# Tail of the expert stage: gate applied per slot, split float32r scatter for the last two expert pairs, and output stores on another queue

A Trainium2 kernel in Tile, reviewed for correctness before it was run.

## The reference

~~~python
import jax
import jax.numpy as jnp
from jax import lax
import numpy as np
D_MODEL = 1024
BATCH = 1
SEQ = 256
DEPTH = 1
CHUNK = 64
MIX_WIDTH = D_MODEL
GLA_HEADS = 4
GLA_DV = (MIX_WIDTH // 2) // GLA_HEADS
GLA_DK = GLA_DV // 2
GLA_GATE_RANK = 16
GLA_GATE_NORM = 16.0
RET_HEADS = 4
RET_DV = (MIX_WIDTH // 2) // RET_HEADS
RET_DK = RET_DV // 2
ROPE_BASE = 10000.0
N_EXPERTS = 32
TOP_K = 4
D_FF = D_MODEL
SWIGLU_ALPHA = 1.702
SWIGLU_LIMIT = 7.0
MOE_BLOCK = 256
LN_EPS = 1e-5
MAX_STREAM_OFFSET = 4096
DEEPNORM_ALPHA = (2.0 * DEPTH) ** 0.25
DEEPNORM_BETA = (8.0 * DEPTH) ** -0.25
PROJ_SIZES = (GLA_HEADS * GLA_DK, GLA_HEADS * GLA_DK, GLA_HEADS * GLA_DV, GLA_HEADS * GLA_DV, GLA_GATE_RANK,
              RET_HEADS * RET_DK, RET_HEADS * RET_DK, RET_HEADS * RET_DV, RET_HEADS * RET_DV)
PROJ_WIDTH = sum(PROJ_SIZES)
VALUE_BLOCKS = (2, 7)
kernel_name = 'hybrid_gla_retention_moe_deepnorm'
def layer_norm(x, g, b):
    xf = x.astype(jnp.float32)
    mu = jnp.mean(xf, -1, keepdims=True)
    var = jnp.mean(jnp.square(xf - mu), -1, keepdims=True)
    y = (xf - mu) * lax.rsqrt(var + LN_EPS) * g.astype(jnp.float32) + b.astype(jnp.float32)
    return y.astype(x.dtype)
def split_cols(t, sizes):
    idx = np.cumsum(sizes)[:-1].tolist()
    return jnp.split(t, idx, axis=-1)
def rotary(t, positions):
    half = t.shape[-1] // 2
    inv_freq = 1.0 / (ROPE_BASE ** jnp.linspace(0.0, 1.0, half, dtype=jnp.float32))
    ang = positions.astype(jnp.float32)[:, :, None, None] * inv_freq
    cos, sin = jnp.cos(ang), jnp.sin(ang)
    t1, t2 = t[..., :half], t[..., half:]
    return jnp.concatenate([t1 * cos - t2 * sin, t1 * sin + t2 * cos], axis=-1)
def chunk_decay_linear_attention(q, k, v, log_a):
    bsz, seq, heads, dk = q.shape
    dv = v.shape[-1]
    n = seq // CHUNK
    q = q.reshape(bsz, n, CHUNK, heads, dk)
    k = k.reshape(bsz, n, CHUNK, heads, dk)
    v = v.reshape(bsz, n, CHUNK, heads, dv)
    b = jnp.cumsum(log_a.reshape(bsz, n, CHUNK, heads, dk), axis=2)
    b_last = b[:, :, -1:]
    eb, enb = jnp.exp(b), jnp.exp(-b)
    qe = q * eb
    s_lo = jnp.einsum('bnihd,bnjhd->bnhij', qe, k * enb)
    s_up = jnp.einsum('bnihd,bnjhd->bnhij', q * enb, k * eb)
    lower = jnp.arange(CHUNK)[:, None] >= jnp.arange(CHUNK)[None, :]
    scores = jnp.where(lower, s_lo, s_up)
    o_intra = jnp.einsum('bnhij,bnjhe->bnihe', scores, v)
    kv = jnp.einsum('bnjhd,bnjhe->bnhde', k * jnp.exp(b_last - b), v)
    dec = jnp.exp(b_last[:, :, 0])
    def step(state, inp):
        kv_c, dec_c = inp
        return state * dec_c[..., None] + kv_c, state
    init = jnp.zeros((bsz, heads, dk, dv), jnp.float32)
    _, prev = lax.scan(step, init, (jnp.moveaxis(kv, 1, 0), jnp.moveaxis(dec, 1, 0)))
    prev = jnp.moveaxis(prev, 0, 1)
    o_inter = jnp.einsum('bnihd,bnhde->bnihe', qe, prev)
    return (o_intra + o_inter).reshape(bsz, seq, heads, dv)
def head_rms_norm(o, g):
    o = o * lax.rsqrt(jnp.mean(jnp.square(o), -1, keepdims=True) + LN_EPS)
    return (o * g).reshape(o.shape[0], o.shape[1], -1)
def head_group_norm(o, g, b):
    mu = jnp.mean(o, -1, keepdims=True)
    var = jnp.mean(jnp.square(o - mu), -1, keepdims=True)
    o = ((o - mu) * lax.rsqrt(var + LN_EPS)).reshape(o.shape[0], o.shape[1], -1)
    return o * g + b
def moe_ffn(h, router_w, router_b, w1, b1, w2, b2):
    bsz, seq, d = h.shape
    xt = h.reshape(-1, d)
    t = xt.shape[0]
    tk = t * TOP_K
    logits = (xt @ router_w + router_b).astype(jnp.float32)
    top_val, top_idx = lax.top_k(logits, TOP_K)
    gates = jax.nn.softmax(top_val, axis=-1)
    flat_e = top_idx.reshape(-1).astype(jnp.int32)
    flat_tok = jnp.repeat(jnp.arange(t, dtype=jnp.int32), TOP_K)
    flat_gate = gates.reshape(-1)
    order = jnp.argsort(flat_e)
    sorted_e = flat_e[order]
    counts = jnp.bincount(flat_e, length=N_EXPERTS).astype(jnp.int32)
    padded = ((counts + MOE_BLOCK - 1) // MOE_BLOCK) * MOE_BLOCK
    start_sorted = jnp.cumsum(counts) - counts
    pad_end = jnp.cumsum(padded)
    pad_start = pad_end - padded
    rank = jnp.arange(tk, dtype=jnp.int32) - start_sorted[sorted_e]
    dest = (pad_start[sorted_e] + rank).astype(jnp.int32)
    n_slots = ((tk + MOE_BLOCK - 1) // MOE_BLOCK) * MOE_BLOCK + N_EXPERTS * MOE_BLOCK
    n_blocks = n_slots // MOE_BLOCK
    slot_tok = jnp.zeros((n_slots,), jnp.int32).at[dest].set(flat_tok[order])
    slot_gate = jnp.zeros((n_slots,), jnp.float32).at[dest].set(flat_gate[order])
    block_start = jnp.arange(n_blocks, dtype=jnp.int32) * MOE_BLOCK
    block_expert = jnp.minimum(jnp.searchsorted(pad_end, block_start, side='right'),
                               N_EXPERTS - 1).astype(jnp.int32)
    def expert_block(args):
        tok, e = args
        xb = xt[tok]
        hh = xb @ w1[e] + b1[e]
        x_glu = jnp.minimum(hh[:, :D_FF], SWIGLU_LIMIT)
        x_lin = jnp.clip(hh[:, D_FF:], -SWIGLU_LIMIT, SWIGLU_LIMIT)
        act = x_glu * jax.nn.sigmoid(SWIGLU_ALPHA * x_glu) * (x_lin + 1.0)
        return act @ w2[e] + b2[e]
    y = lax.map(expert_block, (slot_tok.reshape(n_blocks, MOE_BLOCK), block_expert))
    y = y.reshape(n_slots, d) * slot_gate[:, None].astype(y.dtype)
    out = jnp.zeros((t, d), y.dtype).at[slot_tok].add(y)
    return out.reshape(bsz, seq, d)
def setup_inputs(seed: int = 0) -> dict:
    key = jax.random.key(seed)
    ks = jax.random.split(key, 24)
    f32 = jnp.float32
    def nrm(k, shape, scale):
        return jax.random.normal(k, shape, f32) * scale
    x = nrm(ks[0], (BATCH, SEQ, D_MODEL), 1.0)
    offsets = jax.random.randint(ks[1], (BATCH, 1), 0, MAX_STREAM_OFFSET, dtype=jnp.int32)
    positions = (offsets + jnp.arange(SEQ, dtype=jnp.int32)[None, :]).astype(jnp.int32)
    ln_in_g = 1.0 + nrm(ks[2], (D_MODEL,), 0.02)
    ln_in_b = nrm(ks[3], (D_MODEL,), 0.02)
    col_scale = jnp.concatenate([jnp.full((s,), DEEPNORM_BETA if i in VALUE_BLOCKS else 1.0, f32)
                                 for i, s in enumerate(PROJ_SIZES)])
    w_in = nrm(ks[4], (DEPTH, D_MODEL, PROJ_WIDTH), D_MODEL ** -0.5) * col_scale
    gla_gate_w = nrm(ks[5], (DEPTH, GLA_GATE_RANK, GLA_HEADS * GLA_DK), GLA_GATE_RANK ** -0.5)
    gla_gate_b = nrm(ks[6], (DEPTH, GLA_HEADS * GLA_DK), 0.1)
    gla_norm_g = 1.0 + nrm(ks[7], (DEPTH, GLA_DV), 0.02)
    ret_norm_g = 1.0 + nrm(ks[8], (DEPTH, RET_HEADS * RET_DV), 0.02)
    ret_norm_b = nrm(ks[9], (DEPTH, RET_HEADS * RET_DV), 0.02)
    w_out = nrm(ks[10], (DEPTH, MIX_WIDTH, D_MODEL), MIX_WIDTH ** -0.5 * DEEPNORM_BETA)
    ln1_g = 1.0 + nrm(ks[11], (DEPTH, D_MODEL), 0.02)
    ln1_b = nrm(ks[12], (DEPTH, D_MODEL), 0.02)
    router_w = nrm(ks[13], (DEPTH, D_MODEL, N_EXPERTS), D_MODEL ** -0.5)
    router_b = nrm(ks[14], (DEPTH, N_EXPERTS), 0.01)
    moe_w1 = nrm(ks[15], (DEPTH, N_EXPERTS, D_MODEL, 2 * D_FF), D_MODEL ** -0.5 * DEEPNORM_BETA)
    moe_b1 = nrm(ks[16], (DEPTH, N_EXPERTS, 2 * D_FF), 0.02)
    moe_w2 = nrm(ks[17], (DEPTH, N_EXPERTS, D_FF, D_MODEL), D_FF ** -0.5 * DEEPNORM_BETA)
    moe_b2 = nrm(ks[18], (DEPTH, N_EXPERTS, D_MODEL), 0.02)
    ln2_g = 1.0 + nrm(ks[19], (DEPTH, D_MODEL), 0.02)
    ln2_b = nrm(ks[20], (DEPTH, D_MODEL), 0.02)
    return {'x': x, 'positions': positions, 'ln_in_g': ln_in_g, 'ln_in_b': ln_in_b,
            'w_in': w_in, 'gla_gate_w': gla_gate_w, 'gla_gate_b': gla_gate_b,
            'gla_norm_g': gla_norm_g, 'ret_norm_g': ret_norm_g, 'ret_norm_b': ret_norm_b,
            'w_out': w_out, 'ln1_g': ln1_g, 'ln1_b': ln1_b, 'router_w': router_w,
            'router_b': router_b, 'moe_w1': moe_w1, 'moe_b1': moe_b1, 'moe_w2': moe_w2,
            'moe_b2': moe_b2, 'ln2_g': ln2_g, 'ln2_b': ln2_b}
def reference(x, positions, ln_in_g, ln_in_b, w_in, gla_gate_w, gla_gate_b, gla_norm_g,
              ret_norm_g, ret_norm_b, w_out, ln1_g, ln1_b, router_w, router_b,
              moe_w1, moe_b1, moe_w2, moe_b2, ln2_g, ln2_b):
    bsz, seq, _ = x.shape
    f32 = jnp.float32
    log_gamma = jnp.log1p(-jnp.exp2(-5.0 - jnp.arange(RET_HEADS, dtype=f32)))
    h = layer_norm(x, ln_in_g, ln_in_b)
    for l in range(DEPTH):
        proj = (h @ w_in[l]).astype(f32)
        gq, gk, gv, gg, glr, rq, rk, rv, rg = split_cols(proj, PROJ_SIZES)
        q = gq.reshape(bsz, seq, GLA_HEADS, GLA_DK) * GLA_DK ** -0.5
        k = gk.reshape(bsz, seq, GLA_HEADS, GLA_DK)
        v = gv.reshape(bsz, seq, GLA_HEADS, GLA_DV)
        log_a = jax.nn.log_sigmoid(glr @ gla_gate_w[l].astype(f32) + gla_gate_b[l].astype(f32)) / GLA_GATE_NORM
        log_a = log_a.reshape(bsz, seq, GLA_HEADS, GLA_DK)
        o_gla = chunk_decay_linear_attention(q, k, v, log_a)
        o_gla = head_rms_norm(o_gla, gla_norm_g[l].astype(f32)) * jax.nn.silu(gg)
        q = rotary(rq.reshape(bsz, seq, RET_HEADS, RET_DK), positions)
        k = rotary(rk.reshape(bsz, seq, RET_HEADS, RET_DK), positions) * RET_DK ** -0.5
        v = rv.reshape(bsz, seq, RET_HEADS, RET_DV)
        log_d = jnp.broadcast_to(log_gamma[None, None, :, None], q.shape)
        o_ret = chunk_decay_linear_attention(q, k, v, log_d)
        o_ret = head_group_norm(o_ret, ret_norm_g[l].astype(f32), ret_norm_b[l].astype(f32)) * jax.nn.silu(rg)
        mix = jnp.concatenate([o_gla, o_ret], axis=-1).astype(x.dtype) @ w_out[l]
        h = layer_norm(DEEPNORM_ALPHA * h + mix, ln1_g[l], ln1_b[l])
        ffn = moe_ffn(h, router_w[l], router_b[l], moe_w1[l], moe_b1[l], moe_w2[l], moe_b2[l])
        h = layer_norm(DEEPNORM_ALPHA * h + ffn.astype(h.dtype), ln2_g[l], ln2_b[l])
    return h
_first_inputs = setup_inputs
def setup_inputs(seed=0):
    import zlib
    import numpy as np
    out = dict(_first_inputs(seed))
    spreads = {}
    factors = {'gla_gate_b': 5.308,
     'gla_norm_g': 7.909,
     'ret_norm_g': 8.0,
     'ret_norm_b': 8.0,
     'router_b': 7.313,
     'moe_b1': 8.0,
     'moe_b2': 6.291,
     'ln2_g': 2.838,
     'ln2_b': 2.949}
    for name, (base, spread) in spreads.items():
        noise = np.random.default_rng([zlib.crc32(name.encode()), seed]).standard_normal(out[name].shape)
        drawn = base * np.exp(spread * noise) if base else spread * noise
        out[name] = jnp.asarray(drawn.astype(out[name].dtype))
    for name, factor in factors.items():
        out[name] = (out[name] * factor).astype(out[name].dtype)
    return out
_narrow_inputs = setup_inputs
def setup_inputs(seed=0):
    out = dict(_narrow_inputs(seed))
    wider = {'gla_norm_g': 3.98, 'ret_norm_g': 4.0, 'ret_norm_b': 4.02, 'ln2_g': 3.18, 'ln2_b': 3.19}
    for name, times in wider.items():
        mean = out[name].mean()
        out[name] = (mean + times * (out[name] - mean)).astype(out[name].dtype)
    return out
_drawn_inputs = setup_inputs
def setup_inputs(seed=0):
    import zlib
    import numpy as np
    out = dict(_drawn_inputs(seed))
    spreads = {}
    factors = {}
    for name, (base, spread) in spreads.items():
        noise = np.random.default_rng([zlib.crc32(name.encode()), seed]).standard_normal(out[name].shape)
        drawn = base * np.exp(spread * noise) if base else spread * noise
        out[name] = jnp.asarray(drawn.astype(out[name].dtype))
    for name, factor in factors.items():
        out[name] = (out[name] * factor).astype(out[name].dtype)
    return out
~~~

## The kernel before

This version passed the check below.

Parts that the change does not touch are left out, as marked.

~~~python
import math
from contextlib import ExitStack
import numpy as np
import concourse.bass as bass
import concourse.tile as tile
from concourse import mybir
from concourse.bass import ds
from concourse.masks import make_identity
from concourse._compat import with_exitstack
F32 = mybir.dt.float32
F32R = mybir.dt.float32r
I32 = mybir.dt.int32
U8 = mybir.dt.uint8
AF = mybir.ActivationFunctionType
ALU = mybir.AluOpType
AX = mybir.AxisListType
P = 128
D = 1024
S = 256
KC = D // P
NT = S // P
CH = 64
NCH = S // CH
E = 32
CAP = 64
EPS = 1e-5
ALPHA = 2.0 ** 0.25
BIG = 3.0e38
SIGM = "sigmoid_and_others"
WARM = (12, 24, 5)
WARM2 = 10
NS = 20
WH, WL = 3, 2
TRIG = "trig_and_small"
EXPLN = "natural_log_exp_and_others"
GIN, BIN, G1, B1, G2, B2, RG, RB, GG, IVF, SGN, NROW = 0, 8, 16, 24, 32, 40, 48, 52, 56, 57, 58, 59
@with_exitstack
def tile_layer(ctx: ExitStack, tc: tile.TileContext, x, positions, rows_d, bc_d, gate_d, w_in, wglr_d,
               w_out, rw_d, router_b, bias_d, moe_w1, moe_w2, out):
    nc = tc.nc
    V, A, G, T = nc.vector, nc.scalar, nc.gpsimd, nc.tensor
    def pool(stack, name, bufs=1, **kw):
        return stack.enter_context(tc.tile_pool(name=name, bufs=bufs, **kw))
# ... lines 44 to 48 left out
    def bank(tag, name):
        return psum.tile([P, 512], F32, tag=tag, name=name, bufs=4 if tag == "h" else 2)
    def slot(i, name, dt=F32):
        if i == NS + 1:
            return pair_room(name, dt)
        if i == NS:
            return const.tile([P, 2048], dt, tag="tokA", name=name)
        return slots_pool.tile([P, 2048], dt, tag=f"s{i}", name=name)
    def pair_room(name, dt=F32):
        return mp.tile([P, 2056], dt, tag="ay", name=name)[:, 0:2048]
# ... lines 59 to 66 left out
    CT = ("p (c t) -> p c t", dict(c=2))
# ... lines 68 to 74 left out
    xt = const.tile([P, NT, D], F32, name="xt", tag="tokA")
# ... lines 76 to 98 left out
    ident = const.tile([P, P], F32, name="ident")
# ... lines 100 to 108 left out
    up = const.tile([P, P], U8, name="up")
    G.tensor_copy(up, upf)
    ones = const.tile([P, P], F32, name="ones")
# ... lines 112 to 116 left out
    seats = const.tile([P, CAP], F32, name="seats")
    G.iota(seats, pattern=[[1, CAP]], base=1, channel_multiplier=0, allow_small_or_imprecise_dtypes=True)
    sel = const.tile([P, E], F32, name="sel")
# ... lines 120 to 123 left out
    lx = const.tile([P, NT, E + 4], F32, name="lx")
# ... lines 125 to 132 left out
    def small(name, n, tag, dt=F32):
        return const.tile([P, n], dt, name=name, tag=f"{tag}{n}", bufs=2)
# ... lines 135 to 157 left out
    def stats_tiles(name):
        return (const.tile([P, 2, 6], F32, name=name + "_st", tag="lnst", bufs=2),
                const.tile([P, 2], F32, name=name + "_mv", tag="lnmv", bufs=2))
    highs, lows = [], []
    def split(src, k, n, name, into=None, eng=V):
        if into is None:
            into = (hl.tile([P, 512], F32R, name=name + "_h", tag="wh", bufs=WH),
                    hl.tile([P, 512], F32R, name=name + "_l", tag="wl", bufs=WL))
# ... lines 166 to 171 left out
    res = const.tile([P, NT, D], F32, name="res")
# ... lines 173 to 203 left out
    cols = const.tile([P, NROW], F32, name="cols")
# ... lines 205 to 209 left out
    def chunk(v, k, t=None):
        return v[:, k // 4, :, k % 4, :] if t is None else v[:, k // 4, t, k % 4, :]
    def proj_T(w, name, early=False):
        ps = [bank("h", f"p_{name}{j}").rearrange("p (c t) -> p c t", c=2) for j in range(2)]
        for kh in range(2):
# ... lines 215 to 233 left out
    logs = hl.tile([P, 2048], F32, name="logs", tag="oTh")
# ... lines 235 to 249 left out
    MAGIC = 12582912.0
# ... lines 251 to 266 left out
    ghl = hl.tile([P, 512], F32R, name="glr_hl", tag="wh", bufs=WH)[:, 0:KC * 48].rearrange("p (k n) -> p k n", k=KC)
# ... lines 268 to 286 left out
    ends, eb, enb, edb = cut(hl.tile([P, 2048], F32, name="decays", tag="oTl"), (2 * NCH, 512, 512, 512),
# ... lines 288 to 392 left out
    o = const.tile([P, NT, 8, P], F32, name="o", tag="tokA")
# ... lines 394 to 397 left out
    for t in range(NT):
        for h in range(4):
            A.activation(upf, po[t][:, h, :], AF.Square, accum_out=ms[:, t, h:h + 1])
    ms = ms.rearrange("p t h -> p (t h)")
    V.tensor_scalar(ms, ms, 1.0 / P, None, op0=ALU.mult)
    r = rstd_dve(ms, 8, "rms")
    for t in range(NT):
        for h in range(4):
            if h % 2:
                A.activation(o[:, t, h, :], po[t][:, h, :], AF.Identity, scale=r[:, 4 * t + h:4 * t + h + 1])
            else:
                V.tensor_scalar(o[:, t, h, :], po[t][:, h, :], r[:, 4 * t + h:4 * t + h + 1], None, op0=ALU.mult)
    prs = [bank("y" if h < 2 else "m", f"ps_ret{h}").rearrange("p (b i) -> p b i", b=4) for h in range(4)]
    for c in range(2):
        for par, r in enumerate(half):
            T.matmul(prs[2 * c + par][:, 0:2, :], rotk[r, c, 0:P], rotq[r, c, :], start=True, stop=True)
        for par, r in enumerate(half):
            T.matmul(prs[2 * c + par][:, 2, :], rotk[r, c, P:S], rotq[r, c, P:S], start=True, stop=True)
    for h in range(4):
        V.tensor_mul(sr[:, 0:3:2, h, :], prs[h][:, 0:2, :], dec[:, h, :].rearrange("p (b i) -> p b i", b=2))
        V.tensor_mul(sr[:, 1, h, :], prs[h][:, 2, :], dec[:, h, 0:P])
    po = mixed(sr, rv, "ret")
    for t in range(NT):
        for h in range(4):
            V.bn_stats(gst[:, t, h, :], po[t][:, h, :])
            V.bn_aggr(gmv[:, t, h, :], gst[:, t, h, :])
    r = rstd_dve(gmv[:, :, :, 1].rearrange("p t h -> p (t h)"), 8, "gn")
    for t in range(NT):
        for h in range(4):
            V.tensor_scalar(o[:, t, 4 + h, :], po[t][:, h, :], gmv[:, t, h, 0:1], r[:, 4 * t + h:4 * t + h + 1],
                            op0=ALU.subtract, op1=ALU.mult)
    sl0, sl1, pr0, pr1, rwg, rwb = cut(
        slot(15, "misc2"), (512, 512, 256, 256, 256, 256),
        (None, None, None, None, ("p (k e) -> p k e", dict(k=KC)), ("p (k e) -> p k e", dict(k=KC))))
    nc.sync.dma_start(rwg, rw_d.rearrange("p (k e) -> p k e", k=KC))
    rbt = const.tile([P, E], F32, name="rbt")
    nc.sync.dma_start(rbt, router_b.to_broadcast([P, E]))
    G.tensor_mul(rwb, rwg, cols[:, B1:B1 + KC, None].to_broadcast([P, KC, E]))
    G.tensor_mul(rwg, rwg, cols[:, G1:G1 + KC, None].to_broadcast([P, KC, E]))
    rws = const.tile([P, 2, E], F32, name="rws")
    V.tensor_reduce(rws[:, 0, :], rwg.rearrange("p k e -> p e k"), axis=AX.X, op=ALU.add)
    V.tensor_reduce(rws[:, 1, :], rwb.rearrange("p k e -> p e k"), axis=AX.X, op=ALU.add)
    ncs = const.tile([P, E], F32, name="ncs")
    c0 = const.tile([P, E], F32, name="c0")
# ... lines 442 to 449 left out
    oTh = hl.tile([P, 2048], F32R, name="oTh").rearrange("p (c t) -> p c t", c=8)
    oTl = hl.tile([P, 2048], F32R, name="oTl").rearrange("p (c t) -> p c t", c=8)
    last_sig = None
    for grp, w_g in enumerate((w_gg, w_rg)):
        for hh, pgt in enumerate(proj_T(w_g, f"gate{grp}")):
            pt = bank("m", f"poT{grp}{hh}").rearrange("p (h t) -> p h t", h=2)
            sl = (sl1 if hh else sl0).rearrange("p (c t) -> p c t", c=2)
            last_sig = A.activation(sl, pgt, AF.Sigmoid)
            V.tensor_mul(sl, sl, pgt)
            for h in range(2):
                c = hh * 2 + h
                for t in range(NT):
                    T.transpose(pt[:, h, t * P:(t + 1) * P], o[:, t, grp * 4 + c, :], ident)
                pr_ = pr1 if h else pr0
                if grp == 0:
                    V.scalar_tensor_tensor(pr_, pt[:, h, :], cols[:, GG:GG + 1], sl[:, h, :], op0=ALU.mult, op1=ALU.mult)
                else:
                    A.activation(pr_, pt[:, h, :], AF.Identity, bias=cols[:, RB + c:RB + c + 1], scale=cols[:, RG + c:RG + c + 1])
                    V.tensor_mul(pr_, pr_, sl[:, h, :])
                A.activation(oTh[:, grp * 4 + c, :], pr_, AF.Copy)
                G.tensor_sub(oTl[:, grp * 4 + c, :], pr_, oTh[:, grp * 4 + c, :].bitcast(F32))
    preload(EXPLN, last_sig)
    pm = [[bank("h", f"pm{t}{n}") for n in range(2)] for t in range(NT)]
    def mix_unit(kk, n, parts, t):
        ts = slice(t * P, (t + 1) * P)
        for i, (a, b) in enumerate(((oTh, 0), (oTl, 0), (oTh, 1))):
            mm = T.matmul(pm[t][n], a[:, kk, ts], parts[b][:, 0, :], start=(kk == 0 and i == 0), stop=(kk == 7 and i == 2))
        return mm
    held = {}
    for kk in range(8):
        if kk >= 6:
            sp = cut(slot(3 if kk == 6 else 2, f"w_out{kk}", F32R), (512,) * 4, (None,) * 4)
        for n in range(2):
            parts = split(wo[kk // 2][:, kk % 2:kk % 2 + 1, n * 512:(n + 1) * 512], 1, 512, f"wo{kk}{n}",
                          into=sp[2 * n:2 * n + 2] if kk >= 6 else None)
            if kk < 6:
                for t in range(NT):
                    mix_unit(kk, n, parts, t)
            else:
                held[kk, n] = parts
    mask = const.tile([P, NT, E], F32, name="mask")
    gate = const.tile([P, NT, E], F32, name="gate")
    pos = const.tile([P, NT, E], F32, name="pos")
    top = const.tile([P, NT, 8], F32, name="top")
# ... lines 494 to 496 left out
    chain = [None]
    def in_order(fn):
        with tc.issue_after(chain[0].ins) if chain[0] else ExitStack():
            mm = fn()
        chain[0] = mm or chain[0]
    def stream(t, n, m):
        banks = [bank("h" if t and n else "m", f"ps1T{t}{n}{at}") for at in range(0, 512, m)]
        s1T = sl1 if n else sl0
        tr, rt_ = [], []
        for at in range(0, 512, m):
            cs_ = slice(n * 512 + at, n * 512 + at + m)
            V.scalar_tensor_tensor(res[:, t, cs_], res[:, t, cs_], ALPHA, pm[t][n][:, at:at + m], op0=ALU.mult, op1=ALU.add)
            def turn(at=at, pt=banks[at // m]):
                for k in range(at, at + m, P):
                    last = T.transpose(pt[:, k:k + P], res[:, t, n * 512 + k:n * 512 + k + P], ident)
                done.append(A.activation(s1T[:, at:at + m], pt[:, at:at + m], AF.Copy))
                return last
            def logits(at=at):
                for k in range(at // P, (at + m) // P):
                    last = T.matmul(pls[:, t, :], s1T[:, k * P:(k + 1) * P], rwg[:, 4 * n + k, :],
                                    start=(t == 0 and n == 0 and k == 0), stop=(n == 1 and k == 3), skip_group_check=True)
                return last
            tr.append(turn)
            rt_.append(logits)
        V.bn_stats(ln1[t][0][:, n, :], res[:, t, n * 512:(n + 1) * 512])
        return tr, rt_
    done = []
# ... lines 524 to 537 left out
    def rank(t):
        for j in range(t + 1):
            mm = T.matmul(pk[:, t, :], upto if j == t else ones, mask[:, j, :], start=False, stop=(j == t), skip_group_check=True)
        V.tensor_mul(pos[:, t, :], pk[:, t, :], mask[:, t, :])
        return mm
    def unit(kk, n, t):
        in_order(lambda: mix_unit(kk, n, held[kk, n], t))
    for n in range(2):
        unit(6, n, 0)
        unit(7, n, 0)
    tr0, rt0 = stream(0, 0, 512)
    in_order(tr0[0])
    unit(6, 0, 1)
    tr1, rt1 = stream(0, 1, 512)
    in_order(tr1[0])
    in_order(rt0[0])
    unit(7, 0, 1)
    in_order(rt1[0])
    norm = [route(0)]
    unit(6, 1, 1)
    tr0, rt0 = stream(1, 0, 512)
    in_order(tr0[0])
    unit(7, 1, 1)
    tr1, rt1 = stream(1, 1, 256)
    for fn in (rt0[0], tr1[0], tr1[1], lambda: rank(0), rt1[0], rt1[1]):
        in_order(fn)
    norm.append(route(1))
    for t, (nmr, r) in enumerate(norm):
        with tc.issue_after(done[2 if t == 0 else 4].ins):
            A.activation(res[:, t, :], res[:, t, :], AF.Identity, bias=nmr, scale=r)
    late.close()
    mp = pool(ctx, "mp", side="right", reuse_waits="tile")
    bt = mp.tile([P, 3, 512], F32R, name="bt")
    def load_biases():
        for a in range(3):
            bs = mp.tile([P, 512], F32, name=f"bs{a}", tag="glu", bufs=2)
            for j in range(2):
                q = 2 * a + j
                src = bias_d[32 * (q % 4):32 * (q % 4) + 32, q // 4 * 512:q // 4 * 512 + 512]
                for r0 in (64 * j, 64 * j + 32):
                    with tc.issue_after(chain[0].ins):
                        nc.sync.dma_start(bs[r0:r0 + 32], src)
            with tc.issue_after(lasts["xa"].ins):
                A.activation(bt[:, a, :], bs, AF.Copy)
            for r0 in (32, 96):
                V.tensor_sub(bt[r0:r0 + 32, a, :], bs[r0:r0 + 32], bt[r0:r0 + 32, a, :].bitcast(F32))
    def finish_routing():
        pn = bank("m", "pn")
        for j in range(NT):
            in_order(lambda: T.matmul(pn[:, 0:E], ones, mask[:, j, :], start=(j == 0), stop=(j == NT - 1)))
        most = const.tile([1, 1], F32, name="most")
        mosti = const.tile([1, 1], I32, name="mosti")
        V.tensor_reduce(most, pn[0:1, 0:E], axis=AX.X, op=ALU.max)
        V.tensor_copy(mosti, most)
        for t in range(NT):
            ex = small(f"ex{t}", E, "lt")
            gsum = small(f"gsum{t}", 1, "gsum")
            with tc.issue_after(lasts["xv"].ins):
                V.tensor_scalar(ex, lx[:, t, 0:E], top[:, t, 4:5], None, op0=ALU.subtract)
            A.activation(ex, ex, AF.Exp)
            V.scalar_tensor_tensor(gate[:, t, :], ex, 1.0, mask[:, t, :], op0=ALU.mult, op1=ALU.mult, accum_out=gsum)
            V.reciprocal(gsum, gsum)
            V.tensor_scalar(gate[:, t, :], gate[:, t, :], gsum, None, op0=ALU.mult)
        return mosti
    def gather(pos2, name, between=None):
        hot = mp.tile([P, NT, P], F32, name="hot" + name, tag="hot")
        xg = mp.tile([P, KC, P], F32, name="xg" + name, tag="xg")
        px = [bank("m", f"px{name}{kk}").rearrange("p (k s) -> p k s", k=4) for kk in range(2)]
        def tile_products(t):
            for c in range(KC):
                in_order(lambda: T.matmul(px[c // 4][:, c % 4, :], res[:, t, c * P:(c + 1) * P], hot[:, t, :],
                                          start=(t == 0 and c % 4 == 0), stop=(t == NT - 1 and c % 4 == 3), skip_group_check=True))
        for t in range(NT):
            if between and t:
                in_order(between)
            V.tensor_tensor(hot[:, t, :].rearrange("p (e s) -> p e s", e=2),
                            seats[:, None, :].to_broadcast([P, 2, CAP]),
                            pos2[:, t, :, None].to_broadcast([P, 2, CAP]), op=ALU.is_equal)
            tile_products(t)
        for c in range(KC):
            gs, bs = cols[:, G1 + c:G1 + c + 1], cols[:, B1 + c:B1 + c + 1]
            if c >= 4:
                lasts["xa"] = A.activation(xg[:, c, :], px[c // 4][:, c % 4, :], AF.Identity, bias=bs, scale=gs)
            else:
                lasts["xv"] = V.tensor_scalar(xg[:, c, :], px[c // 4][:, c % 4, :], gs, bs, op0=ALU.mult, op1=ALU.add)
        return hot, xg
    def pair_product(ps, lhs, k, ws, last=False, first=False):
        for i in range(2):
            in_order(lambda: T.matmul(ps[i * CAP:(i + 1) * CAP, :], lhs[:, k, i * CAP:(i + 1) * CAP], ws[i],
                                      start=first, stop=last, skip_group_check=True))
    def set_bias(ps, bsel, nb, at=0, last=False):
        r0 = 64 * (nb % 2)
        in_order(lambda: T.matmul(ps, bsel[r0:r0 + 64, :], bt[r0:r0 + 64, nb // 2, at:at + ps.shape[-1]], start=not last, stop=last,
                                  skip_group_check=True, tile_position=(r0, 0)))
    def selector(sel2, name):
        bsel = mp.tile([P, P], F32R, name="bsel" + name, tag="bsel")
        G.tensor_copy(bsel.rearrange("p (e s) -> p e s", e=2), sel2[:, :, None].to_broadcast([P, 2, CAP]))
        return bsel
    def hidden(xg, sel2, load, name, within=None, bias_last=False, head=0):
        bsel = selector(sel2, name)
        blocks = (0, 2, 1, 3)
        ps = [bank("h", f"ph{name}{b}") for b in blocks]
        ws = {}
        def product(k, j):
            b = blocks[j]
            if k == 0 and not bias_last:
                set_bias(ps[j], bsel, b)
            if k not in ws:
                ws[k] = [load("w1", i, k) for i in range(2)]
            pair_product(ps[j], xg, k, [w[:, b * 512:(b + 1) * 512] for w in ws[k]], k == KC - 1 and not bias_last, k == 0 and bias_last)
        for jj in (range(2), range(2, 4)):
            for k in range(head):
                for j in jj:
                    product(k, j)
        for k in range(KC):
            if k >= head:
                for j in range(4):
                    product(k, j)
            if within and k in within:
                within[k]()
        if bias_last:
            for j, b in enumerate(blocks):
                set_bias(ps[j], bsel, b, last=True)
        turns_, sigs = zip(*(activate(hf, ps[2 * hf:2 * hf + 2], name) for hf in range(2)))
        return turns_, bsel, sigs[-1]
    def turned(turns_, name, tag="y", home=None):
        if home is None:
            home = pair_room("ay" + name)
        aT, y = home[:, 0:D].rearrange("p (k s) -> p k s", k=KC), home[:, D:2 * D]
        for turn in turns_:
            turn(aT, tag)
        return aT, y
    last_act = [None]
    def activate(hf, ps, name):
        pglu, plin = ps
        glu = mp.tile([P, 512], F32, name=f"glu{name}{hf}", tag="glu", bufs=2)
        with tc.issue_after(last_act[0].ins) if hf else ExitStack():
            V.tensor_scalar(glu, pglu, 7.0, None, op0=ALU.min)
        sig = A.activation(pglu, glu, AF.Sigmoid, scale=1.702)
        V.tensor_scalar(plin, plin, 7.0, -7.0, op0=ALU.min, op1=ALU.max)
        V.tensor_mul(glu, glu, pglu)
        last_act[0] = V.scalar_tensor_tensor(glu, plin, 1.0, glu, op0=ALU.add, op1=ALU.mult)
        units = glu.rearrange("s (g p k) -> s g k p", g=2, k=2)
        def turn(aT, tag):
            pa = bank(tag, f"pa{name}{hf}").rearrange("p (k s) -> p k s", k=4)
            for k in range(4):
                in_order(lambda: T.transpose(pa[:, k, :], units[:, k // 2, k % 2, :], ident))
            A.activation(aT[:, hf * 4:hf * 4 + 4, :], pa, AF.Copy)
        return turn, sig
    def biased(bsel, name, tag="y"):
        py = [bank(tag, f"py{name}{n}") for n in range(2)]
        for n in range(2):
            set_bias(py[n], bsel, 4 + n)
        return py
    def outputs(aT, y, py, load, name, between=None):
        for g in range(4):
            ws = [load("w2", i, g) for i in range(2)]
            for k in range(2):
                for n in range(2):
                    pair_product(py[n], aT, 2 * g + k, [w.rearrange("p (k n) -> p k n", k=2)[:, k, n * 512:(n + 1) * 512] for w in ws],
                                 g == 3 and k == 1)
            if g == 0 and between:
                between()
        for n in range(2):
            A.activation(y[:, n * 512:(n + 1) * 512], py[n], AF.Copy)
        return y
    def gated(hot, gate2, name):
        hog = mp.tile([P, NT, P], F32, name="hog" + name, tag="hog")
        for t in range(NT):
            h_ = hot[:, t, :].rearrange("p (e s) -> p e s", e=2)
            G.tensor_tensor(hog[:, t, :].rearrange("p (e s) -> p e s", e=2), h_,
                            gate2[:, t, :, None].to_broadcast([P, 2, CAP]), op=ALU.mult)
        pg_ = bank("m", "pg" + name).rearrange("p (t s) -> p t s", t=4)
        for t in range(NT):
            in_order(lambda: T.transpose(pg_[:, t, :], hog[:, t, :], ident))
        gT = mp.tile([P, NT, P], F32, name="gT" + name, tag="gT", bufs=2)
        A.activation(gT, pg_[:, 0:NT, :], AF.Copy)
        return gT
    def row_slot(i, c_, name):
        rs = slot(i, name).rearrange("p (a n) -> p a n", a=2)
        nc.sync.dma_start(rs[0:1], rows_d[c_:c_ + 16, :].rearrange("(o a k) p -> o a (k p)", o=1, a=2))
        return rs
    def spread(row, tag, name):
        ps = bank(tag, name)
        in_order(lambda: T.matmul(ps, ones[0:1, :], row, start=True, stop=True))
        return ps
    st2 = const.tile([P, NT, 2, 6], F32, name="st2")
    mv2 = const.tile([P, NT, 2], F32, name="mv2")
    nmr2 = const.tile([P, 1], F32, name="nmr2")
    def scatter(y, gT, at, n, name, stats=False, tag="m", first=False):
        for t in range(NT):
            po = bank(tag, f"po{name}{at}{t}")
            in_order(lambda: T.matmul(po[:, 0:n], gT[:, t, :], y[:, at:at + n], start=True, stop=True))
            if first:
                V.tensor_copy(acc[:, t, at:at + n], po[:, 0:n])
            else:
                V.tensor_add(acc[:, t, at:at + n], acc[:, t, at:at + n], po[:, 0:n])
            if stats:
                V.bn_stats(st2[:, t, at // 512, :], acc[:, t, at:at + n])
    order = [5, 14, 17, 6, 7, 13, 16, 18, 19, 8, 9, NS, 0, 1, 11, NS + 1, 12, 10, 4, 3, 2, 15]
    ring = [s_ for s_ in order if s_ < NS]
    seq = [0]
    kept = None
    def next_slot():
        while True:
            i = seq[0]
            seq[0] += 1
            s_ = order[i] if i < len(order) else ring[(i - len(order)) % NS]
            if s_ != kept:
                return s_
    NP = E // 2
    hots, xgs = {}, {}
    def begin(p, between=None):
        hots[p], xgs[p] = gather(pos[:, :, 2 * p:2 * p + 2], f"_{p}", between)
    begin(0, lambda: rank(1))
    acc = None
    gb2 = None
    gTs, ys = {}, {}
    routed = []
    def gates(p):
        if p == 0:
            routed.append(finish_routing())
        gTs[p] = gated(hots[p], gate[:, :, 2 * p:2 * p + 2], f"_{p}")
    def finish(p):
        for n in range(2):
            scatter(ys[p], gTs[p], n * 512, 512, f"_{p}", tag="my"[n], first=(p == 0))
    def residual(rs):
        for n in range(2):
            ns = slice(n * 512, (n + 1) * 512)
            pg1, pb1 = (spread(rs[0:1, a, ns], "m", f"h1{n}{a}") for a in range(2))
            for t in range(NT):
                h1 = mp.tile([P, 512], F32, name=f"h1_{n}{t}", tag="glu", bufs=2)
                V.scalar_tensor_tensor(h1, res[:, t, ns], ALPHA, pg1, op0=ALU.mult, op1=ALU.mult)
                V.tensor_add(acc[:, t, ns], acc[:, t, ns], h1)
                V.scalar_tensor_tensor(acc[:, t, ns], pb1, ALPHA, acc[:, t, ns], op0=ALU.mult, op1=ALU.add)
    def gains(rs):
        for n in range(2):
            ns = slice(n * 512, (n + 1) * 512)
            for a in range(2):
                A.activation(rs[:, a, ns], spread(rs[0:1, a, ns], "m", f"gb2{a}{n}"), AF.Copy)
    def middle(p):
        if p == 0:
            gates(0)
            load_biases()
            return
        finish(p - 1)
        if p == 5:
            residual(row_slot(next_slot(), G1, "gb1"))
        if p == NP - 2:
            gains(gb2)
    def loader(p, name):
        def load(what, i, g):
            w = slot(next_slot(), f"{what}{name}{i}_{g}")
            if what == "w1":
                nc.sync.dma_start(w, moe_w1[0, 2 * p + i][g * P:(g + 1) * P, :])
            else:
                nc.sync.dma_start(w.rearrange("p (k n) -> p k n", k=2),
                                  moe_w2[0, 2 * p + i][g * 2 * P:(g + 1) * 2 * P, :].rearrange("(p k) n -> p k n", k=2))
            return w
        return load
    waiting = None
    for p in range(NP):
        nm = f"_{p}"
# ... lines 801 to 803 left out
        if p == 1:
            acc = const.tile([P, NT, D], F32, name="acc", tag="tokA")
        if p == NP - 2:
            kept = next_slot()
            gb2 = row_slot(kept, G2, "gb2")
        within = {1: lambda: middle(p)}
        if p == NP - 1:
            fused = []
            def hold():
                fused.extend(bank("m", f"fused{t}") for t in range(NT))
                for t in range(NT):
                    in_order(lambda: T.matmul(fused[t], ident, acc[:, t, 512:D], start=True, stop=False, skip_group_check=True))
            def turn_waiting():
                waiting[0:0] = turned(waiting.pop(0), waiting[-1], "m")
            within = {3: turn_waiting, 6: hold}
        turns_, bsel, last_sig = hidden(xgs[p], sel[:, 2 * p:2 * p + 2], load, nm, within=within, bias_last=(p == 0), head=3 if p == NP - 1 else 0)
        if p + 1 < NP:
            begin(p + 1)
        if p < NP - 2:
            ys[p] = outputs(*turned(turns_, nm), biased(bsel, nm), load, nm)
        elif p == NP - 2:
            waiting = [turns_, biased(bsel, nm), load, nm]
    preload(EXPLN, last_sig)
    L = NP - 1
    aT, y = None, None
    both = []
    def between():
        both.extend(turned(turns_, nm, "h", slot(next_slot(), "ay_last")))
    ys[L - 1] = outputs(*waiting, between=between)
    aT, y = both
    y_old = ys[L - 1]
    py = biased(bsel, "_last", "h")
    cs = [slice(n * 512, (n + 1) * 512) for n in range(2)]
    for g in range(2):
        ws = [load("w2", i, g).rearrange("p (k n) -> p k n", k=2) for i in range(2)]
        for k in range(2):
            for n in range(2):
                pair_product(py[n], aT, 2 * g + k, [w[:, k, cs[n]] for w in ws])
        if g == 0:
            scatter(y_old, gTs[L - 1], 0, 512, "_old", tag="y")
            for t in range(NT):
                in_order(lambda: T.matmul(fused[t], gTs[L - 1][:, t, :], y_old[:, 512:D], start=False, stop=False, skip_group_check=True))
    loads = []
    for n in range(2):
        ws = [slot(next_slot(), f"w2{nm}{i}_c{n}").rearrange("p (k n) -> p k n", k=4) for i in range(2)]
        for g in range(2):
            for k in ((slice(0, 1), slice(1, 2)) if n and g else (slice(0, 2),)):
                for i in range(2):
                    src = moe_w2[0, 2 * L + i][(2 + g) * 2 * P:(3 + g) * 2 * P, cs[n]].rearrange("(p k) n -> p k n", k=2)
                    with tc.issue_after(loads[-1].ins) if loads else ExitStack():
                        loads.append(nc.sync.dma_start(ws[i][:, 2 * g:2 * g + 2, :][:, k, :], src[:, k, :]))
        for k in range(4):
            if n and k == 2:
                scatter(y, gTs[L], 0, 512, "_last", stats=True, tag="y")
            pair_product(py[n], aT, 4 + k, [w[:, k, :] for w in ws], k == 3)
        A.activation(y[:, cs[n]], py[n], AF.Copy)
    for t in range(NT):
        in_order(lambda: T.matmul(fused[t], gTs[L][:, t, :], y[:, 512:D], start=False, stop=True, skip_group_check=True))
        V.bn_stats(st2[:, t, 1, :], fused[t])
    done_slot = next_slot()
    pz = [bank("h", f"pz{n}") for n in range(2)]
    for n in range(2):
        in_order(lambda: T.matmul(pz[n], ones[0:1, :], gb2[0:1, 1, cs[n]], start=True, stop=False, skip_group_check=True))
    warm2 = bank("y", "warm2")
    for _ in range(WARM2):
        in_order(lambda: T.transpose(warm2[:, 0:P], ident, ident))
    def norm_out(src, name):
        ob = slot(done_slot, "out" + name).rearrange("p (t n) -> p t n", t=NT)
        for t in (1, 0):
            V.bn_aggr(mv2[:, t, :], st2[:, t])
        ve, r = small("ln2_v" + name, 2, "_v"), small("ln2_y" + name, 2, "_y")
        last = V.tensor_scalar(ve, mv2[:, :, 1], EPS, None, op0=ALU.add)
        A.activation(r, ve, AF.Ln)
        A.activation(r, r, AF.Exp, scale=-0.5)
        u = slot(spare, "u" + name).rearrange("p (t n) -> p t n", t=NT)
        def after(fn):
            nonlocal last
            with tc.issue_after(last.ins):
                last = fn()
        def centre(t, n):
            after(lambda: V.scalar_tensor_tensor(u[:, t, cs[n]], src(t, n), mv2[:, t, 0:1], gb2[:, 0, cs[n]], op0=ALU.subtract, op1=ALU.mult))
        centre(1, 0)
        after(lambda: newton(r, small("ln2_w" + name, 2, "_w"), ve))
        dg = mp.tile([P, P], F32, name="dg" + name, tag="bsel")
        A.activation(dg, ident, AF.Copy, scale=r[:, 1:2])
        centre(1, 1)
        for n in range(2):
            in_order(lambda: T.matmul(pz[n], dg, u[:, 1, cs[n]], start=False, stop=True, skip_group_check=True))
            lasts["out"] = A.activation(ob[:, 1, cs[n]], pz[n], AF.Copy)
            nc.sync.dma_start(out[0, P:2 * P, cs[n]], ob[:, 1, cs[n]])
        for n in range(2):
            centre(0, n)
            after(lambda: V.scalar_tensor_tensor(ob[:, 0, cs[n]], u[:, 0, cs[n]], r[:, 0:1], gb2[:, 1, cs[n]], op0=ALU.mult, op1=ALU.add))
            nc.sync.dma_start(out[0, 0:P, cs[n]], ob[:, 0, cs[n]])
    spare = next_slot()
    norm_out(lambda t, n: fused[t] if n else acc[:, t, cs[0]], "")
    with tc.issue_after(lasts["out"].ins):
        for t in range(NT):
            A.activation(acc[:, t, 512:D], fused[t], AF.Copy)
    count = nc.values_load(routed[0][0:1, 0:1], min_val=0, max_val=S)
    w1r = moe_w1[0].rearrange("e d n -> (e d) n")
    w2r = moe_w2[0].rearrange("e d n -> (e d) n")
    free = [s_ for s_ in ring if s_ not in (kept, done_slot, spare)]
    chain[0] = None
    with tc.If(count > CAP):
        for r in range(1, S // CAP):
            V.tensor_scalar(pos, pos, -float(CAP), None, op0=ALU.add)
            with tc.For_i(0, NP, 1) as p:
                nm = f"_r{r}"
                chain[0] = None
                hot, xg = gather(pos[:, :, 0:2], nm)
                gT = gated(hot, gate[:, :, 0:2], nm)
                at_ = [0]
                def load(what, i, g):
                    w = slot(free[at_[0] % len(free)], f"{what}{nm}{i}_{g}")
                    at_[0] += 1
                    if what == "w1":
                        nc.sync.dma_start(w, w1r[ds(p * (2 * D) + (i * D + g * P), P), :])
                    else:
                        nc.sync.dma_start(w.rearrange("p (k n) -> p k n", k=2),
                                          w2r[ds(p * (2 * D) + (i * D + g * 2 * P), 2 * P), :].rearrange("(p k) n -> p k n", k=2))
                    return w
                turns_, bsel, _ = hidden(xg, sel[:, 0:2], load, nm)
                y = outputs(*turned(turns_, nm), biased(bsel, nm), load, nm)
                for n in range(2):
                    scatter(y, gT, n * 512, 512, nm)
                for tl in (pos, gate, sel):
                    tmp = mp.tile([P, NT, E], F32, name="turn", tag="hog")
                    tmp = tmp if tl is not sel else tmp[:, 0, :]
                    V.tensor_copy(tmp[..., 0:E - 2], tl[..., 2:E])
                    V.tensor_copy(tmp[..., E - 2:E], tl[..., 0:2])
                    V.tensor_copy(tl, tmp)
        chain[0] = None
        for t in range(NT):
            for c in range(2):
                V.bn_stats(st2[:, t, c, :], acc[:, t, cs[c]])
        pz = [bank("h", f"pzr{n}") for n in range(2)]
        for n in range(2):
            in_order(lambda: T.matmul(pz[n], ones[0:1, :], gb2[0:1, 1, cs[n]], start=True, stop=False, skip_group_check=True))
        preload(EXPLN, A.activation(nmr2, st2[:, 0, 0, 0:1], AF.Copy))
        norm_out(lambda t, n: acc[:, t, cs[n]], "_r")
_OUT = (1, S, D)
def _laid_out(i):
    f = np.float32
    inv_freq = f(1) / (f(10000) ** np.linspace(0, 1, 32, dtype=f))
    rows = np.concatenate([np.asarray(v).reshape(-1) for v in (
        i['ln_in_g'], i['ln_in_b'], i['ln1_g'], i['ln1_b'], i['ln2_g'], i['ln2_b'], i['ret_norm_g'], i['ret_norm_b'], i['gla_norm_g'],
        np.tile(inv_freq, 4), np.tile(np.repeat(f([-1, 1]), 32), 2))]).reshape(NROW, P)
    bc = np.stack([np.asarray(i[n]).reshape(-1) for n in ('ln_in_g', 'ln_in_b')])
    gate = np.concatenate([i['gla_gate_w'][0], i['gla_gate_b'], np.zeros((15, S), f)])
    wglr = np.asarray(i['w_in'])[0][:, 1536:1552].reshape(KC, P, 16).transpose(1, 0, 2).reshape(P, KC * 16)
    rw = np.asarray(i['router_w'])[0].reshape(KC, P, E).transpose(1, 0, 2).reshape(P, KC * E)
# ... lines 956 to 959 left out
    for q in range(2):
        bias[32 * q:32 * q + 32, 1] = b2[:, q * 512:(q + 1) * 512]
    return {'x': i['x'], 'positions': i['positions'], 'rows': rows, 'bc': bc, 'gate': gate, 'w_in': i['w_in'],
            'wglr': wglr, 'w_out': i['w_out'], 'rw': rw, 'router_b': i['router_b'],
            'bias': bias.reshape(P, 1024), 'moe_w1': i['moe_w1'], 'moe_w2': i['moe_w2']}
def kernel(**inputs):
    import concourse.bacc as _bacc
    from concourse.bass_utils import run_bass_kernel_spmd as _run
    nc = _bacc.Bacc("TRN2", target_bir_lowering=False, num_devices=1)
    arrays, args = {}, []
    for name, a in _laid_out(inputs).items():
        a = np.ascontiguousarray(a)
        arrays[f"in_{name}_dram"] = a
        args.append(nc.dram_tensor(f"in_{name}_dram", a.shape, mybir.dt.from_np(a.dtype), kind="ExternalInput").ap())
    args.append(nc.dram_tensor("out_0_dram", _OUT, F32, kind="ExternalOutput").ap())
# ... lines 975 to 979 left out
~~~

## The change

For the last two expert pairs the one-hot scatter matrix is kept ungated, so it is exact in float32r, and the gate is applied per slot while the expert output leaves PSUM. Each gated output is split into a float32r high part and a float32r remainder. Two float32r products then replace one float32 product in the critical tail. The output stores move to the scalar queue so that they are issued beside the activations that produce half of them.

~~~diff
--- before.py
+++ after.py
@@ -698,10 +698,11 @@
                                  g == 3 and k == 1)
             if g == 0 and between:
                 between()
         for n in range(2):
-            A.activation(y[:, n * 512:(n + 1) * 512], py[n], AF.Copy)
-        return y
+            if y is not None:
+                A.activation(y[:, n * 512:(n + 1) * 512], py[n], AF.Copy)
+        return y if y is not None else py
     def gated(hot, gate2, name):
         hog = mp.tile([P, NT, P], F32, name="hog" + name, tag="hog")
         for t in range(NT):
             h_ = hot[:, t, :].rearrange("p (e s) -> p e s", e=2)
@@ -712,8 +713,23 @@
             in_order(lambda: T.transpose(pg_[:, t, :], hog[:, t, :], ident))
         gT = mp.tile([P, NT, P], F32, name="gT" + name, tag="gT", bufs=2)
         A.activation(gT, pg_[:, 0:NT, :], AF.Copy)
         return gT
+    def gated_slots(hot, gate2, name):
+        gT = mp.tile([P, NT, P], F32R, name="gT" + name, tag="gT", bufs=2)
+        pg_ = bank("m", "pg" + name).rearrange("p (t s) -> p t s", t=4)
+        for t in range(NT):
+            in_order(lambda: T.transpose(pg_[:, t, :], hot[:, t, :], ident))
+        for t in range(NT):
+            in_order(lambda: T.matmul(pg_[:, NT, 0:2], hot[:, t, :], gate2[:, t, :], start=(t == 0), stop=(t == NT - 1), skip_group_check=True))
+        A.activation(gT, pg_[:, 0:NT, :], AF.Copy)
+        gs = const.tile([P, 1], F32, name="gs" + name, tag="nmr1", bufs=2)
+        for i in range(2):
+            A.activation(gs[i * CAP:(i + 1) * CAP], pg_[i * CAP:(i + 1) * CAP, NT, i:i + 1], AF.Copy)
+        return gT, gs
+    def split_rows(py, gs, hi, lo):
+        A.activation(hi, py, AF.Copy, scale=gs)
+        V.scalar_tensor_tensor(lo, py, gs, hi.bitcast(F32), op0=ALU.mult, op1=ALU.subtract)
     def row_slot(i, c_, name):
         rs = slot(i, name).rearrange("p (a n) -> p a n", a=2)
         nc.sync.dma_start(rs[0:1], rows_d[c_:c_ + 16, :].rearrange("(o a k) p -> o a (k p)", o=1, a=2))
         return rs
@@ -756,9 +772,9 @@
     routed = []
     def gates(p):
         if p == 0:
             routed.append(finish_routing())
-        gTs[p] = gated(hots[p], gate[:, :, 2 * p:2 * p + 2], f"_{p}")
+        gTs[p] = (gated if p < NP - 2 else gated_slots)(hots[p], gate[:, :, 2 * p:2 * p + 2], f"_{p}")
     def finish(p):
         for n in range(2):
             scatter(ys[p], gTs[p], n * 512, 512, f"_{p}", tag="my"[n], first=(p == 0))
     def residual(rs):
@@ -828,22 +844,34 @@
     aT, y = None, None
     both = []
     def between():
         both.extend(turned(turns_, nm, "h", slot(next_slot(), "ay_last")))
-    ys[L - 1] = outputs(*waiting, between=between)
-    aT, y = both
-    y_old = ys[L - 1]
+    def halves(name):
+        w = slot(next_slot(), name, F32R).rearrange("p (a n) -> p a n", a=2)
+        return w[:, 0, :], w[:, 1, :]
+    def add_up(ps, parts, gT, t, n, start, stop):
+        for i, v in enumerate(parts):
+            in_order(lambda: T.matmul(ps, gT[:, t, :], v[:, n * 512:(n + 1) * 512], start=start and i == 0, stop=stop and i == 1, skip_group_check=True))
+    old, new = halves("y_old"), halves("y_last")
+    waiting[1] = None
+    py_old = outputs(*waiting, between=between)
+    for n in range(2):
+        split_rows(py_old[n], gTs[L - 1][1], *(v[:, n * 512:(n + 1) * 512] for v in old))
+    aT, _ = both
     py = biased(bsel, "_last", "h")
     cs = [slice(n * 512, (n + 1) * 512) for n in range(2)]
     for g in range(2):
         ws = [load("w2", i, g).rearrange("p (k n) -> p k n", k=2) for i in range(2)]
         for k in range(2):
             for n in range(2):
                 pair_product(py[n], aT, 2 * g + k, [w[:, k, cs[n]] for w in ws])
         if g == 0:
-            scatter(y_old, gTs[L - 1], 0, 512, "_old", tag="y")
             for t in range(NT):
-                in_order(lambda: T.matmul(fused[t], gTs[L - 1][:, t, :], y_old[:, 512:D], start=False, stop=False, skip_group_check=True))
+                po = bank("y", f"po_old{t}")
+                add_up(po, old, gTs[L - 1][0], t, 0, True, True)
+                V.tensor_add(acc[:, t, 0:512], acc[:, t, 0:512], po)
+            for t in range(NT):
+                add_up(fused[t], old, gTs[L - 1][0], t, 1, False, False)
     loads = []
     for n in range(2):
         ws = [slot(next_slot(), f"w2{nm}{i}_c{n}").rearrange("p (k n) -> p k n", k=4) for i in range(2)]
         for g in range(2):
@@ -853,14 +881,20 @@
                     with tc.issue_after(loads[-1].ins) if loads else ExitStack():
                         loads.append(nc.sync.dma_start(ws[i][:, 2 * g:2 * g + 2, :][:, k, :], src[:, k, :]))
         for k in range(4):
             if n and k == 2:
-                scatter(y, gTs[L], 0, 512, "_last", stats=True, tag="y")
+                for t in range(NT):
+                    po = bank("y", f"po_last{t}")
+                    add_up(po, new, gTs[L][0], t, 0, True, True)
+                    V.tensor_add(acc[:, t, 0:512], acc[:, t, 0:512], po)
+                    V.bn_stats(st2[:, t, 0, :], acc[:, t, 0:512])
             pair_product(py[n], aT, 4 + k, [w[:, k, :] for w in ws], k == 3)
-        A.activation(y[:, cs[n]], py[n], AF.Copy)
-    for t in range(NT):
-        in_order(lambda: T.matmul(fused[t], gTs[L][:, t, :], y[:, 512:D], start=False, stop=True, skip_group_check=True))
-        V.bn_stats(st2[:, t, 1, :], fused[t])
+        split_rows(py[n], gTs[L][1], *(v[:, cs[n]] for v in new))
+    for i in range(2):
+        for t in range(NT):
+            in_order(lambda: T.matmul(fused[t], gTs[L][0][:, t, :], new[i][:, 512:D], start=False, stop=(i == 1), skip_group_check=True))
+            if i:
+                V.bn_stats(st2[:, t, 1, :], fused[t])
     done_slot = next_slot()
     pz = [bank("h", f"pz{n}") for n in range(2)]
     for n in range(2):
         in_order(lambda: T.matmul(pz[n], ones[0:1, :], gb2[0:1, 1, cs[n]], start=True, stop=False, skip_group_check=True))
@@ -889,13 +923,13 @@
         centre(1, 1)
         for n in range(2):
             in_order(lambda: T.matmul(pz[n], dg, u[:, 1, cs[n]], start=False, stop=True, skip_group_check=True))
             lasts["out"] = A.activation(ob[:, 1, cs[n]], pz[n], AF.Copy)
-            nc.sync.dma_start(out[0, P:2 * P, cs[n]], ob[:, 1, cs[n]])
+            nc.scalar.dma_start(out[0, P:2 * P, cs[n]], ob[:, 1, cs[n]])
         for n in range(2):
             centre(0, n)
             after(lambda: V.scalar_tensor_tensor(ob[:, 0, cs[n]], u[:, 0, cs[n]], r[:, 0:1], gb2[:, 1, cs[n]], op0=ALU.mult, op1=ALU.add))
-            nc.sync.dma_start(out[0, 0:P, cs[n]], ob[:, 0, cs[n]])
+            lasts["out"] = nc.scalar.dma_start(out[0, 0:P, cs[n]], ob[:, 0, cs[n]])
     spare = next_slot()
     norm_out(lambda t, n: fused[t] if n else acc[:, t, cs[0]], "")
     with tc.issue_after(lasts["out"].ins):
         for t in range(NT):
~~~

## The check

The check is the build for the chip, then a run in the instruction-level simulator with its race detector on. The run must end, and the outputs must be finite and agree with the reference within bounds. The ways it can end:

A. it passes
B. a data race: two accesses to the same memory (SBUF, PSUM or DRAM) that nothing orders, a PSUM bank conflict among them
C. a semaphore race: a wait that different increments can meet, or an increment or clear that is not ordered with a wait and can change what the wait sees
D. deadlock or hang: instructions wait on each other for ever, whether the build finds the cycle, the simulator stops, or the run times out
E. NaN or inf turns up in an output or on the way
F. wrong values: finite, but they differ from the reference by more than the check allows
G. a read of memory that was never written or still holds another tile's data, or an access out of bounds
H. the build refuses the kernel: no space, an operand or instruction that the hardware rules do not allow, or a check of the builder such as low-precision accumulation
I. the chip stops the program with an error

## The review, before the run

**Ring slots (riskiest).** `halves("y_old")` and `halves("y_last")` take two extra ring entries. With `kept` skipped, the ring has 19 slots. The tail now draws these entries:
- 2 halves
- 2 old w2 loads, then `ay_last`, then 6 more old w2 loads
- 4 last-pair w2 loads
- 4 column-half loads
- `done_slot` and `spare`

That is 21, so exactly two wrap: `done_slot` lands on the `y_old` slot and `spare` on the `y_last` slot.
- `y_old` is last read by the `add_up(fused[t], old, ...)` matmuls under `g == 0`. The `ob` tile is written much later.
- `y_last` is last read by the `new[i][:, 512:D]` matmuls. `u` is first written in `centre(1, 0)`, which needs `mv2`, built from `bn_stats` of those same products.

The halves' predecessors are w1 tiles of pair 14, released after `hidden(14)`. The other loads reuse slots released by earlier PE work, so no cycle forms. `free` still excludes both wrapped slots.

**PSUM tags.** `fused` holds both "m" banks and nothing else asks for "m" before the `If`. "y" goes `py_old` (2), `po_old` (2), `po_last` (2), `warm2`, each after the previous pair is evacuated. "h" use is unchanged.

**PSUM access order.** In `split_rows`, ScalarE reads a bank and VectorE reads it afterwards, ordered by the `hi` operand. PE writes other banks meanwhile.

**`gated_slots` bank.** Two transposes fill `pg_[:, 0:2, :]`, then a two-step group fills `pg_[:, 2, 0:2]`. By the Trainium skill's PSUM page, the group's `start` clears written bits over the bank and leaves data, so the transposes survive. The second step finds its own bits set and adds. All ACT reads follow in program order, and same-bank dependencies are tracked.

**Gate layout.** `hot[:, t, :]` as stationary operand against `gate2[:, t, :]` gives [128 slots, 2]. Slots of expert `i` occupy partitions `i*CAP:(i+1)*CAP` and take column `i`, which is correct. Empty slots get gate 0 and a zero row in `gT`; their `py` is finite.

**`gs` lifetime.** It uses tag "nmr1" with `bufs=2`, matching what `small` forms. The layer-norm `nmr` values end with the `res` activations, so the two slots hold pairs 14 and 15. The existence of that tag sits in omitted lines; otherwise the cost is a tiny new tag.

**`gT` lifetime.** Two buffers hold pairs 14 and 15. `middle(14)` calls `finish(13)`, which still gets a plain tile. `middle` is not called for pair 15, so no tuple reaches `scatter`.

**`waiting[1] = None`.** After `turn_waiting` the list is `[aT, y, py, load, nm]`, so index 1 is `y`. `outputs` then returns `py`. The unwritten `y` half is never read.

**Groups.** `fused[t]` starts with the identity product in `hold`, the old parts use `start=False, stop=False`, and the last ends at `i == 1`. `po` starts on `hi` and stops on `lo`. Mixing float32 and float32r in one group already occurs in `hidden`.

**Numerics and dtypes.** One-hot entries are exact in float32r. `lo` is computed from the same float32 product minus rounded `hi`, so the pair keeps nearly float32 accuracy. `AF.Copy` with a pointer `scale` already exists in `dg`. The `lo` instruction has one PSUM and one SBUF tensor input, which is legal.

**Statistics.** `st2[:, t, 0, :]` comes from `acc` after pair 15 is added, and `st2[:, t, 1, :]` from completed `fused`.

**Output queue.** `nc.scalar.dma_start` follows the writers of `ob` by tracked dependencies. `lasts["out"]` is now the last store, and `issue_after` already accepts DMA instructions in `loads`. ACT waits there for VectorE, but VectorE waits for no later ACT work. A second `norm_out` must wait for the first store before reusing `done_slot`.

The least trusted place is the exact wrap of `done_slot` and `spare` onto the new tiles, and it closes.

Chances: A 87%, B 3%, C 1%, D 3%, E 1%, F 2%, G 1%, H 2%, I 0%.
Forecast: A

## The result

The version passed the check.

## An earlier try

An earlier version of this change deadlocked:

~~~text
DeadlockException: Deadlock detected!
Tile px_r10_5507 (needed by I-5493, BassTileLoopBlock from kernel.py::944) is waiting for a slot of tag 'm' of pool 'psum' (bufs=2); all of that tag's slots are held by fused0_5245, fused1_5246.
If the tiles on a line above must be live at the same time, raise bufs= for their tag or give some of them another tag.
  line 1008, in kernel: with tile.TileContext(nc, schedule_with_timeline_sim=True) as tc:
~~~

From that version to this one:

~~~diff
--- before.py
+++ after.py
@@ -922,29 +922,30 @@
         A.activation(dg, ident, AF.Copy, scale=r[:, 1:2])
         centre(1, 1)
         for n in range(2):
             in_order(lambda: T.matmul(pz[n], dg, u[:, 1, cs[n]], start=False, stop=True, skip_group_check=True))
             lasts["out"] = A.activation(ob[:, 1, cs[n]], pz[n], AF.Copy)
             nc.scalar.dma_start(out[0, P:2 * P, cs[n]], ob[:, 1, cs[n]])
         for n in range(2):
             centre(0, n)
             after(lambda: V.scalar_tensor_tensor(ob[:, 0, cs[n]], u[:, 0, cs[n]], r[:, 0:1], gb2[:, 1, cs[n]], op0=ALU.mult, op1=ALU.add))
-            nc.scalar.dma_start(out[0, 0:P, cs[n]], ob[:, 0, cs[n]])
+            lasts["out"] = nc.scalar.dma_start(out[0, 0:P, cs[n]], ob[:, 0, cs[n]])
     spare = next_slot()
     norm_out(lambda t, n: fused[t] if n else acc[:, t, cs[0]], "")
+    with tc.issue_after(lasts["out"].ins):
+        for t in range(NT):
+            A.activation(acc[:, t, 512:D], fused[t], AF.Copy)
     count = nc.values_load(routed[0][0:1, 0:1], min_val=0, max_val=S)
     w1r = moe_w1[0].rearrange("e d n -> (e d) n")
     w2r = moe_w2[0].rearrange("e d n -> (e d) n")
     free = [s_ for s_ in ring if s_ not in (kept, done_slot, spare)]
     chain[0] = None
     with tc.If(count > CAP):
-        for t in range(NT):
-            A.activation(acc[:, t, 512:D], fused[t], AF.Copy)
         for r in range(1, S // CAP):
             V.tensor_scalar(pos, pos, -float(CAP), None, op0=ALU.add)
             with tc.For_i(0, NP, 1) as p:
                 nm = f"_r{r}"
                 chain[0] = None
                 hot, xg = gather(pos[:, :, 0:2], nm)
                 gT = gated(hot, gate[:, :, 0:2], nm)
                 at_ = [0]
                 def load(what, i, g):
~~~

## Why

**The fused banks.** The earlier try decides this place.
- In code order the holder comes first. `fused` takes both banks of tag "m" in `hold`, during the last pair.
- The waiter comes later. `px_r10` is drawn by `gather` in the `tc.For_i` loop inside `tc.If(count > CAP)`.
- The earlier version had the last reads of `fused`, the copies `A.activation(acc[:, t, 512:D], fused[t], AF.Copy)`, inside the `If`, ahead of that loop. The build reported that the loop block waits for a slot of tag 'm' and that "all of that tag's slots are held by fused0_5245, fused1_5246".
- The passing version, like the kernel before the change, makes the copies before the `If`, so both banks are free when the loop asks. The message does not show why copies ahead of the loop did not free the banks. It is likely that `fused`, which is written and read outside the conditional block as well as inside it, is not released inside it.
- The second edited line, `lasts["out"] = nc.scalar.dma_start(...)`, keeps the copies behind the last store on the scalar engine. It was edited in the same step, so no run isolates it, but the message points at the banks.

**Ring slots.** The two `halves` raise the tail's draws from 19 to 21, over 19 usable slots. `done_slot` therefore wraps onto `y_old` and `spare` onto `y_last`.
- The last reads of `y_old` are the `add_up(fused[t], old, ...)` products under `g == 0`.
- The last reads of `y_last` are the `new[i][:, 512:D]` products. The `u` tile on `spare` is first written after `mv2`, which needs `bn_stats` of those products.
- A draw that wrapped onto a tile whose last reader itself waits for the newcomer's first write would deadlock (not run).

**Accumulation in `gated_slots`.** The order is both transposes, then the two gate products. As the Trainium skill's page "PSUM — Partial Sum Buffer" has it, the first product's `start` clears bits over the bank and leaves data, so the transposed columns survive. The second product finds its columns set and adds. A `start=True` product to other columns of that bank, between the two, would make the second overwrite the first tile's gates (not run).

**Numerics.** For the last two pairs `gT` now holds only 0 and 1, so narrowing it to float32r loses nothing. The gate enters once per part: `scale=gs` for `hi`, and `py * gs - hi` for `lo`. Keeping the gates in a float32r `gT` would round them with no remainder to repair it. Leaving `gs` out of `lo` would give wrong sums (neither run).

**Statistics.** `bn_stats` of `fused[t]` runs only under `if i:`, after the `lo` product closes the sum. Taking it at `i == 0` would normalise from an incomplete row.

**The list edit.** After `turn_waiting` the list is `[aT, y, py, load, nm]`, so `waiting[1] = None` removes `y`. Done before that call, it would remove `py`.

**Small tiles.** `gs` and `gT` each have two buffers, and pairs 14 and 15 are live together. The conditional path uses `gated`, so no third `gs` appears.

**Not settled.** Nothing shows whether the data made `count > CAP` true, so the loops under the `If` are known to build but not known to have run. The margin of the comparison and any gain in time are not shown either.

## On a chip

By the Trainium skill's page "PSUM — Partial Sum Buffer", two engines reading one bank and quadrant at once raise a collision on trn2; in `split_rows` the `lo` instruction reads `hi`, which by itself puts VectorE's read of `py` after ScalarE's. Nothing shown states how many bits float32r keeps on the chip, so the accuracy of the high and remainder products there rests on the simulator's model.

## The review in hindsight

The forecast was right. The step that it called riskiest was counting the ring: 21 draws over 19 slots, so `done_slot` and `spare` land on the two new tiles, each shown to be past its last reader. The reading of `gated_slots` and of `waiting[1]` also held, and the review said openly that the "nmr1" tag rests on lines left out.

One gap lies in the PSUM paragraph: "`fused` holds both "m" banks and nothing else asks for "m" before the `If`." It stops at the `If`. Inside it, `gather` asks for two "m" banks and `gated` for another, so the open question was what frees `fused` before then. The answer is the pair of copies between `norm_out` and `tc.If(count > CAP)`, which the review does not quote for that purpose. The quoted sentence is true as far as it goes, and the copies stand there unchanged from the kernel before, which passed; the earlier try, which had them inside the `If`, deadlocked at this place.

## What to carry to other kernels

When tiles hold every slot of a tag up to a conditional block or loop, find their last reader and check that it stands before the block if anything inside asks for that tag. In the earlier try here, last reads inside the block, ahead of the inner loop, did not free the slots. When a change adds draws from a slot ring, recount from the first new draw to the last and compare each wrapped draw with the last reader of the tile it lands on.
